# A change to a kernel

A Trainium2 kernel in raw Bass. Each change is traced through the code before it is run; then its result is given, and at the end why.

## The inputs

From the reference program:

~~~python
D_MODEL = 1024
BATCH = 1
SEQ = 2048
DEPTH = 2
GRID_W = 64
CTX_LEN = 256
HEAD_DIM = 64
ROPE_BASE = 10000.0
LN_EPS = 1e-5
A_HEADS = D_MODEL // 256
A_KV_HEADS = A_HEADS // 2
A_GROUP = A_HEADS // A_KV_HEADS
A_WIDTH = A_HEADS * HEAD_DIM
A_KV_WIDTH = A_KV_HEADS * HEAD_DIM
WINDOW = 128
B_HEADS = 3 * D_MODEL // 512
B_QK_DIM = 32
B_V_DIM = 2 * B_QK_DIM
B_QK_WIDTH = B_HEADS * 2 * B_QK_DIM
B_WIDTH = B_HEADS * B_V_DIM
Q_BLOCK = 128
C_HEADS = 3 * D_MODEL // 512
C_WIDTH = C_HEADS * HEAD_DIM
C_GATE_WIDTH = 2 * 2 * C_HEADS
CHUNK = 64
D_MIX = A_WIDTH + B_WIDTH + C_WIDTH
D_IN = 2 * A_WIDTH + 2 * A_KV_WIDTH + 2 * B_QK_WIDTH + 2 * B_WIDTH + 5 * C_WIDTH + C_GATE_WIDTH
ALPHA = (2 * DEPTH) ** 0.25
BETA = (8 * DEPTH) ** -0.25
kernel_name = "hymba_style_diffusion_hybrid_block"
_drawn_inputs = setup_inputs
def setup_inputs(seed: int = 0) -> dict:
    key = jax.random.key(seed)
    ks = jax.random.split(key, 16)
    def nrm(k, shape, s):
        return jax.random.normal(k, shape, jnp.float32) * s
    return {
        "x": nrm(ks[0], (BATCH, SEQ, D_MODEL), 1.0),
        "c": nrm(ks[1], (BATCH, D_MODEL), 1.0),
        "ctx": nrm(ks[2], (BATCH, CTX_LEN, D_MODEL), 1.0),
        "c_ctx": nrm(ks[3], (D_MODEL,), 1.0),
        "w_mod": nrm(ks[4], (DEPTH, D_MODEL, 3 * D_MODEL), 0.5 * D_MODEL ** -0.5),
        "b_mod": nrm(ks[5], (DEPTH, 3 * D_MODEL), 0.02),
        "w_in": nrm(ks[6], (DEPTH, D_MODEL, D_IN), D_MODEL ** -0.5),
        "attn_sink": nrm(ks[7], (DEPTH, A_HEADS), 0.5),
        "diff_lambda": nrm(ks[8], (DEPTH, 4, B_QK_DIM), 0.1),
        "diff_norm_g": 1.0 + nrm(ks[9], (DEPTH, B_V_DIM), 0.02),
        "mlstm_i_bias": nrm(ks[10], (DEPTH, 2, C_HEADS), 0.1),
        "mlstm_f_bias": jnp.linspace(3.0, 6.0, C_HEADS, dtype=jnp.float32) + nrm(ks[11], (DEPTH, 2, C_HEADS), 0.1),
        "mlstm_norm_g": 1.0 + nrm(ks[12], (DEPTH, C_WIDTH), 0.02),
        "w_out": nrm(ks[13], (DEPTH, D_MIX, D_MODEL), BETA * D_MIX ** -0.5),
        "ln_g": 1.0 + nrm(ks[14], (DEPTH, D_MODEL), 0.02),
        "ln_b": nrm(ks[15], (DEPTH, D_MODEL), 0.02),
    }
def setup_inputs(seed=0):
    import zlib
    import numpy as np
    out = dict(_drawn_inputs(seed))
    spreads = {}
    factors = {'ctx': 8.0,
     'c_ctx': 5.493,
     'b_mod': 8.0,
     'attn_sink': 64.0,
     'diff_lambda': 8.0,
     'diff_norm_g': 49.661,
     'mlstm_i_bias': 64.0,
     'mlstm_f_bias': 2.951,
     'mlstm_norm_g': 64.0}
    for name, (base, spread) in spreads.items():
        noise = np.random.default_rng([zlib.crc32(name.encode()), seed]).standard_normal(out[name].shape)
        drawn = base * np.exp(spread * noise) if base else spread * noise
        out[name] = jnp.asarray(drawn.astype(out[name].dtype))
    for name, factor in factors.items():
        out[name] = (out[name] * factor).astype(out[name].dtype)
    return out
~~~

## The kernel

This version passes the check below. Parts that the changes do not touch are left out, as marked.

~~~python
from contextlib import ExitStack
import numpy as np
import concourse.bass as bass
from concourse import mybir
F32 = mybir.dt.float32
BF16 = mybir.dt.bfloat16
ALU = mybir.AluOpType
ACT = mybir.ActivationFunctionType
AX = mybir.AxisListType
P = 128
DM = 1024
KT = DM // P
DEPTH = 2
SEQ, CTX = 2048, 256
TOK = SEQ + CTX
NT = TOK // P
NTL = SEQ // P
HD = 64
A_HEADS, A_KV = 4, 2
B_HEADS, B_QK = 6, 32
C_HEADS = 6
# ... lines 22 to 29 left out
TILES = 16
# ... lines 31 to 33 left out
class Chain:
    def __init__(self, eng, sem):
        self.eng, self.sem, self.base, self.n = eng, sem, 0, 0
    def turn(self, base):
# ... lines 38 to 60 left out
def modulation(k, l, names):
    nc, io, d, ps = k.nc, k.io, k.d, k.ps
    with ExitStack() as st:
        sb = k.buffers(st)
# ... lines 65 to 95 left out
        def _(dve):
            dve.wait_ge(b_ld, 16)
            for c in range(NC2):
                dve.wait_ge(done, c + 1)
                nc.vector.tensor_tensor(mod[:, c * W:(c + 1) * W], ps[0:2, c, 0:W],
                                        brow[:, c * W:(c + 1) * W], ALU.add).then_inc(added, 1)
            dve.wait_ge(cols_ld, 64)
            nc.vector.tensor_scalar(k.modc[:, 1, :, :], k.modc[:, 1, :, :], 1.0, None, ALU.add).then_inc(added, 1)
            dve.wait_ge(added, NC2 + 1)
def natural_project(k, l, hT, s, with_ctx):
    nc, io, d, ps = k.nc, k.io, k.d, k.ps
    with ExitStack() as st:
        sb = k.buffers(st)
# ... lines 109 to 115 left out
        turned, h_ready, kept = s["turned"], s["h_ready"], s["kept"]
# ... lines 117 to 120 left out
        def _(sp):
            sp.wait_ge(k.copied["x_copied"], 32)
            sp.wait_ge(k.copied["pad_st"], 64)
            for u in range(2):
                sp.sem_inc(n_st[u], 16)
# ... lines 126 to 128 left out
            def store(i, u, values=False):
# ... lines 130 to 133 left out
                sp.dma_start(d["nat"][bass.ds(i * (2 * P) + u * P, P), :], nt[:, u, :]).then_inc(n_st[u], 16)
            def store_va(i, u, row):
                sp.dma_start(d["va"][bass.ds(row, P), :], nt[:, u, 0:P]).then_inc(n_st[u], 16)
            with sp.Fori(0, PAIRS - 1) as i:
                for u in range(2):
                    sp.wait_ge(turned, 2 * i + (u + 1))
                    sp.dma_start(xt[:, u, :], d["x"][bass.ds(i * (2 * P) + (u + 2) * P, P), :]).then_inc(x_ld[u], 16)
# ... lines 141 to 148 left out
        def _(pe):
            pe.sem_inc(prod, HEAD)
            def turn(i, u, t):
                for j in range(KT):
                    tr = nc.tensor.transpose(ps[:, j // 4, (j % 4) * P:(j % 4 + 1) * P],
                                             xt[:, u, j * P:(j + 1) * P], k.ident[:])
                tr.then_inc(turned, 1)
# ... lines 156 to 186 left out
        def _(dve):
            dve.sem_inc(z_free, 3)
            def modulate(t, u, r):
                dve.wait_ge(turned, t + 1)
                dve.wait_ge(prod, 6 * t + 6)
                dve.wait_ge(kept, t + 1)
# ... lines 193 to 197 left out
            def gates(i, u):
# ... lines 199 to 225 left out
        def _(act):
            act.sem_inc(v_free, 3)
            def body(i, u):
# ... lines 229 to 236 left out
                nc.scalar.copy(nt[:, u, VB:SB], ps[:, 3, 0:CW]).then_inc(v_free, 1)
# ... lines 238 to 240 left out
                nc.scalar.copy(nt[:, u, VM:SC], ps[:, 5, 0:CW]).then_inc(v_free, 1)
# ... lines 242 to 245 left out
            def values(i, u):
                for n, (c, lo, w) in enumerate(((0, VA, P), (1, VB, CW), (3, VM, CW))):
                    act.wait_ge(prod, 12 * i + (3 * u + HEAD + n + 1))
                    nc.scalar.copy(nt[:, u, lo:lo + w], ps[:, 2 + c, 0:w]).then_inc(v_free, 1)
                act.wait_ge(v_free, 6 * i + (3 * u + 6))
                act.sem_inc(s["values_ready"], 1)
# ... lines 252 to 259 left out
        def _(pool):
            pool.sem_inc(kept, 2)
            with pool.Fori(0, PAIRS) as i:
                for u in range(2):
                    pool.wait_ge(h_ready, 2 * i + (u + 1))
                    nc.gpsimd.tensor_copy(hT[:, :, bass.ds(i * (2 * P) + u * P, P)], hs[:, u, :, :]).then_inc(kept, 1)
def transposed_project(k, l, hT, s, kinds, first, pairs, out):
    nc, io, d, ps = k.nc, k.io, k.d, k.ps
# ... lines 268 to 272 left out
    with ExitStack() as st:
        sb = k.buffers(st)
# ... lines 275 to 284 left out
        which = 1 if split else 0
        blocks = [(u, b) for u in range(2) for b in range(NB)]
        @block.sync
        def _(sp):
            for u in range(2):
                sp.sem_inc(o_st[u], 16 * parts)
# ... lines 291 to 299 left out
            def turn(i, more):
                for n, (u, b) in enumerate(blocks):
                    store(i, n, u, b)
                    if b == NB - 1 and more:
                        sp.wait_ge(prod, 2 * NB * i + NB * (u + 1))
                        sp.dma_start(wt[:, u, :, :], io["w_tr"][l, bass.ds(2 * i + (first + 2 + u), 1), :, :, :]
                                     .rearrange("o p k n -> p (o k) n")).then_inc(w_ld[u], 16)
            if pairs > 1:
                with sp.Fori(0, pairs - 1) as i:
                    turn(i, True)
            turn(pairs - 1, False)
            for u in range(2):
                sp.wait_ge(o_st[u], 16 * parts * (1 + NB * pairs))
        def loop(eng, body):
            if pairs > 1:
                with eng.Fori(0, pairs) as i:
# ... lines 316 to 341 left out
        def _(act):
            act.sem_inc(evac, NB)
            def body(i):
                for n, (u, b) in enumerate(blocks):
# ... lines 346 to 350 left out
                    else:
                        nc.scalar.copy(qs[:, n % 2, 0:w], ps[:, b, 0:w]).then_inc(evac, 1)
            loop(act, body)
        @block.vector
        def _(dve):
            link = Chain(dve, chain)
            steps = 3 * 2 * NB + R
            dve.sem_inc(rot_free, 2)
            dve.sem_inc(done, 2)
            if R:
                dve.wait_ge(tab_ld, 32)
            def body(i):
                link.turn(steps * i)
                r = 0
                for n, (u, b) in enumerate(blocks):
# ... lines 366 to 370 left out
                    if rope[u] and b < 4:
# ... lines 372 to 377 left out
                        if split:
                            link(nc.vector.tensor_tensor(t1[:, v, 0:w], t1[:, v, 0:w], t2[:, v, 0:w], ALU.add))
                            src = t1[:, v, 0:w]
                        else:
                            last = nc.vector.tensor_tensor(ob[:, v, 0, 0:w], t1[:, v, 0:w], t2[:, v, 0:w], ALU.add)
                    elif not split:
                        factor = 1.0 if rope[u] else kinds[u]
                        last = nc.vector.tensor_scalar(ob[:, v, 0, 0:w], src, factor, None, ALU.mult)
                    if split:
                        link(nc.vector.tensor_copy(ob[:, v, 0, 0:w], src))
                        link(nc.vector.tensor_tensor(t2[:, v, 0:w], src, ob[:, v, 0, 0:w], ALU.subtract))
                        link(nc.vector.tensor_copy(ob[:, v, 1, 0:w], t2[:, v, 0:w]))
                        last = nc.vector.tensor_tensor(ob[:, v, 2, 0:w], t2[:, v, 0:w], ob[:, v, 1, 0:w], ALU.subtract)
                    last.then_inc(done, 1)
                assert not split or link.n == steps
            loop(dve, body)
UNITS = 2 * C_HEADS
PAIRS_C = C_HEADS // 2
SV = HD + 1
PV = 2 * SV
KEY, INTER, UPDATE, FLOOR = range(4)
DIRS = ((0, 32), (32, 64))
def mlstm_gates(k, l, s, cols, knat, v1):
    nc, io, d, ps = k.nc, k.io, k.d, k.ps
    with ExitStack() as st:
# ... lines 403 to 425 stand in the diff
            sp.wait_ge(cleared, 1)
            for h in range(C_HEADS):
                sp.dma_start(v1[:, :, h, 0:HD], d["nat"][:, VM + h * HD:VM + (h + 1) * HD].rearrange("(c p) v -> p c v", p=P)
# ... lines 429 to 435 stand in the diff
            for way, (lo, _) in enumerate(DIRS):
                sp.dma_start(d["u"][6 * way:6 * way + 6, :], tmp[lo:lo + 6, :]).then_inc(row_st, 16)
                sp.dma_start(d["decay"][6 * way:6 * way + 6, :], decay[lo:lo + 6, :]).then_inc(row_st, 16)
            sp.wait_ge(row_st, 64)
            sp.wait_ge(v_ld, 16 * C_HEADS)
        @block.gpsimd
        def _(pool):
            nc.gpsimd.memset(v1[:], 1.0).then_inc(cleared, 1)
            pool.wait_ge(cleared, 1)
# ... lines 445 to 458 stand in the diff
            scan = nc.vector.tensor_tensor_scan
            scan(out=b[0:32, :], data0=keep[0:32, :], data1=logf[0:32, :], initial=0.0, op0=ALU.mult, op1=ALU.add)
            scan(out=b[32:64, ::-1], data0=keep[32:64, ::-1], data1=logf[32:64, ::-1], initial=0.0, op0=ALU.mult, op1=ALU.add)
            scan(out=m[32:64, ::-1], data0=logf[32:64, ::-1], data1=gi[32:64, ::-1], initial=0.0, op0=ALU.add, op1=ALU.max)
            link(scan(out=m[0:32, SEQ:TOK], data0=logf[0:32, SEQ:TOK], data1=gi[0:32, SEQ:TOK], initial=0.0,
                      op0=ALU.add, op1=ALU.max))
            link(scan(out=m[0:32, 0:SEQ], data0=logf[0:32, 0:SEQ], data1=gi[0:32, 0:SEQ],
                      initial=m[0:32, TOK - 1:TOK], op0=ALU.add, op1=ALU.max))
            chunks = lambda t: t.rearrange("r (c t) -> r c t", t=P)
            mc, bc = chunks(m[:]), chunks(b[:])
            nc.vector.tensor_tensor(tmp[:], b[:], m[:], ALU.subtract)
            nc.vector.tensor_tensor(stat[:, KEY, :], gi[:], b[:], ALU.subtract)
            nc.vector.memset(mprev[:], 0.0)
            nc.vector.tensor_tensor(delta[0:32, :], bc[0:32, :, P - 1], mc[0:32, :, P - 1], ALU.subtract)
            link(nc.vector.tensor_tensor(delta[32:64, :], bc[32:64, :, 0], mc[32:64, :, 0], ALU.subtract))
            nc.vector.tensor_copy(mprev[0:32, 1:NTL], mc[0:32, 0:NTL - 1, P - 1])
            nc.vector.tensor_copy(mprev[0:32, 0:1], mc[0:32, NT - 1, P - 1:P])
            nc.vector.tensor_copy(mprev[0:32, NTL + 1:NT], mc[0:32, NTL:NT - 1, P - 1])
            link(nc.vector.tensor_copy(mprev[32:64, 0:NT - 1], mc[32:64, 1:NT, 0]))
            wide = lambda t: t[:].unsqueeze(2).to_broadcast([64, NT, P])
            nc.vector.tensor_tensor(chunks(stat[:, INTER, :]), chunks(tmp[:]), wide(mprev), ALU.add)
            nc.vector.tensor_tensor(chunks(stat[:, UPDATE, :]), chunks(stat[:, KEY, :]), wide(delta), ALU.add)
            link(nc.vector.tensor_tensor(decay[:], delta[:], mprev[:], ALU.add))
            dve.wait_ge(act_s, 6)
# ... lines 483 to 495 stand in the diff
            link(nc.scalar.activation(stat[:, FLOOR, :], m[:], ACT.Exp, scale=-1.0))
            link(nc.scalar.activation(decay[:], decay[:], ACT.Exp))
            act.sem_inc(kept, 2)
            with act.Fori(0, NT // 2) as i:
# ... lines 500 to 520 stand in the diff
    with ExitStack() as st:
        sb = k.buffers(st)
        kw = sb("kw", [P, 2, 2, C_HEADS, HD])
        dec = sb("dec", [P, 2, PAIRS_C, NT])
        block = st.enter_context(nc.Block())
        d_ld, weighed, prod, stepped = s["d_ld"], s["weighed"], s["prod"], s["stepped"]
        head = [(NT - 2, NT - 1, NT - 1, NT - 2), (NT - 1, NT - 2, 0, NTL - 1)]
        def steps(eng, body):
            for n, c in enumerate(head):
                body(n, n % 2, *c)
            with eng.Fori(0, (NTL - 2) // 2) as i:
                for u in range(2):
                    body(2 * i + (2 + u), u, 2 * i + u, (NTL - 1 - u) - 2 * i, 2 * i + (u + 1), (NTL - 2 - u) - 2 * i)
            body(NTL, 0, NTL - 2, 1, NTL - 1, 0)
        @block.sync
        def _(sp):
            by_half = d["decay"].rearrange("(w p h) c -> h w p c", w=2, h=2)
            for h in range(2):
# ... lines 539 to 541 left out
        def _(pool):
            nc.gpsimd.memset(states[:, NT // 2:NTL, :, :, :], 0.0).then_inc(s["cleared3"], 1)
            def body(n, u, f, b, fn, bn):
                pool.wait_ge(prod, n + 1)
                for way, c in ((0, f), (1, b)):
                    op = nc.gpsimd.tensor_tensor(
                        kw[:, u, way, :, :], knat[:, bass.ds(c, 1), :].rearrange("p o (h e) -> p (o h) e", e=HD),
                        cols[:, bass.ds(c, 1), UPDATE, way * C_HEADS:(way + 1) * C_HEADS].rearrange("p o h -> p (o h)")
                        .unsqueeze(2).to_broadcast([P, C_HEADS, HD]), ALU.mult)
# ... lines 551 to 553 left out
        def _(pe):
            pe.sem_inc(prod, 2)
            def body(n, u, f, b, fn, bn):
                pe.wait_ge(weighed, n + 1)
                pe.wait_ge(stepped, n + 1)
                for way, c in ((0, f), (1, b)):
                    for p in range(PAIRS_C):
                        mm = nc.tensor.matmul(ps[:, 2 * u + way, p * PV:(p + 1) * PV],
                                              kw[:, u, way, 2 * p:2 * p + 2, :].rearrange("p h e -> p (h e)"),
                                              v1[:, bass.ds(c, 1), 2 * p:2 * p + 2, :].rearrange("p o h e -> p (o h e)"),
# ... lines 564 to 567 left out
        def _(dve):
            dve.sem_inc(stepped, 1)
            nc.vector.memset(states[:, 0:NT // 2, :, :, :], 0.0)
# ... lines 571 to 573 left out
            def body(n, u, f, b, fn, bn):
                dve.wait_ge(prod, n + 3)
                dve.wait_ge(stepped, n + 2)
                for way, c, cn in ((0, f, fn), (1, b, bn)):
                    for p in range(PAIRS_C):
                        for h in range(2):
                            half, at = slice(64 * h, 64 * h + 64), slice(h * SV, (h + 1) * SV)
                            state = lambda c: states[half, bass.ds(c, 1), way, p, at].rearrange("p o e -> p (o e)")
                            op = nc.vector.scalar_tensor_tensor(
                                out=state(cn), in0=state(c), scalar=dec[half, way, p, bass.ds(c, 1)],
                                in1=ps[half, 2 * u + way, p * PV + h * SV:p * PV + (h + 1) * SV],
                                op0=ALU.mult, op1=ALU.add)
                op.then_inc(stepped, 1)
            steps(dve, body)
def mlstm_outputs(k, l, s, cols, v1, states, with_ctx):
    nc, io, d, ps = k.nc, k.io, k.d, k.ps
    CHUNKS = NT if with_ctx else NTL
    with ExitStack() as st:
        sb = k.buffers(st)
        mask = sb("mask", [P, 2, P])
        kt = sb("kt", [P, 2, PAIRS_C, P])
        qt = sb("qt", [P, 2, PAIRS_C, P])
        qd = sb("qd", [P, 2, PAIRS_C, 2, P])
# ... lines 597 to 602 left out
        yt = sb("yt", [P, 2, C_HEADS * HD])
        block = st.enter_context(nc.Block())
        (m_ld, c_ld, y_st, cleared, logits, gated, scored, mixed, intra, inter, inter_free, chain, y_done) = (
# ... lines 606 to 609 left out
        def _(sp):
            sp.dma_start(mask[:], io["causal"]).then_inc(m_ld, 16)
            sp.wait_ge(cleared, 1)
            def load(c, u):
                span = bass.ds(c * P, P)
# ... lines 615 to 621 left out
            def store(c, u):
                sp.wait_ge(y_done, c + (1 + 2))
                sp.dma_start(d["y"][bass.ds(c * P, P), 640:DM], yt[:, u, :]).then_inc(y_st[u], 16)
            for u in range(2):
                sp.sem_inc(y_st[u], 16)
# ... lines 627 to 632 left out
            with sp.Fori(0, CHUNKS // 2 - 2) as i:
# ... lines 634 to 649 left out
        def _(pe):
            def score(c, u, turn):
                pe.wait_ge(c_ld[u], 16 * LOADS * turn + 16 * LOADS)
# ... lines 653 to 692 left out
        def _(dve):
            link = Chain(dve, chain)
            nc.vector.memset(qd[:], 0.0).then_inc(cleared, 1)
# ... lines 696 to 703 left out
            def finish(c, u):
                stat = lambda f, lo, hi: cols[:, bass.ds(c, 1), f, lo:hi].rearrange("p o n -> p (o n)")
# ... lines 706 to 708 left out
                for way in range(2):
                    lo = way * C_HEADS
                    nc.vector.tensor_tensor(
# ... lines 712 to 714 left out
                        .to_broadcast([P, PAIRS_C, 2, SV]), ALU.mult).then_inc(inter_free, 1)
# ... lines 716 to 735 left out
        def _(pool):
            pool.sem_inc(y_done, 2)
            pool.sem_inc(mixed, 4)
            pool.wait_ge(m_ld, 16)
            def logit(c, u, turn):
                pool.wait_ge(c_ld[u], 16 * LOADS * turn + 16 * LOADS)
                pool.wait_ge(mixed, 2 * c + 2)
                nc.gpsimd.tensor_tensor(gate[:, u, :, :].rearrange("p (w h) t -> p w h t", w=2),
                                        ur[:, u, :, :].rearrange("p (w h) t -> p w h t", w=2),
                                        mask[:].unsqueeze(2).to_broadcast([P, 2, C_HEADS, P]), ALU.add).then_inc(logits, 1)
            def add(c, u, turn):
                pool.wait_ge(chain, 5 * c + 5)
                pool.wait_ge(y_st[u], 16 * turn + 16)
                nc.gpsimd.tensor_tensor(yt[:, u, :].rearrange("p (h e) -> p h e", e=HD), both[:, u, 0:C_HEADS, :],
                                        both[:, u, C_HEADS:, :], ALU.add).then_inc(y_done, 1)
# ... lines 751 to 758 left out
def mlstm(k, l, s, with_ctx):
    with ExitStack() as st:
        sb = k.buffers(st)
        cols = sb("cols", [P, NT, 4, UNITS])
        v1 = sb("v1", [P, NT, C_HEADS, SV])
        knat = sb("knat", [P, NT, C_HEADS * HD])
# ... lines 765 to 768 left out
def window(k, l, s, with_ctx, ahead):
    nc, io, d, ps = k.nc, k.io, k.d, k.ps
# ... lines 771 to 773 left out
    with ExitStack() as st:
        sb = k.buffers(st)
# ... lines 776 to 789 left out
        c_ld, ld, v_ld, y_st, cleared, scored, maxed, chain, weighed, turned, ev_a, ev_d, summed, o_out, back, y_done = (
# ... lines 791 to 808 left out
        def _(sp):
# ... lines 810 to 813 left out
            sp.wait_ge(cleared, 1)
            def load(n, u, local):
                for g in range(A_KV):
                    sp.dma_start(qt[64 * g:64 * g + 64, u, 2 * g:2 * g + 2, :],
                                 d["qa"][g, :, bass.ds(n * P, P)].rearrange("(h e) t -> e h t", e=HD)).then_inc(ld[u], 16)
                if local:
                    sp.dma_start(kw[:, u, :], d["ka"][:, bass.ds(n * P, 3 * WIN)]).then_inc(ld[u], 16)
            def load_v(n, u):
                sp.dma_start(vw[:, u, :, :], d["va"][bass.ds(n * P, 3 * WIN), :].rearrange("(c p) v -> p c v", p=P)
                             ).then_inc(v_ld[u], 16)
# ... lines 824 to 829 left out
            def store(n, u):
                sp.wait_ge(y_done, n + 2)
                sp.dma_start(d["y"][bass.ds(n * P, P), 0:A_HEADS * HD], yt[:, u, :]).then_inc(y_st[u], 16)
            for u in range(2):
                sp.sem_inc(y_st[u], 16)
# ... lines 835 to 856 left out
        def _(pe):
            pe.sem_inc(summed, 2)
            pe.sem_inc(turned, 2)
# ... lines 860 to 872 left out
            def turn(n, g, nk, outputs=None, among=None):
# ... lines 874 to 876 left out
                for t in range(nk):
# ... lines 878 to 882 left out
                    for h in range(2):
                        tr = nc.tensor.transpose(ps[:, bank, at + h * P:at + (h + 1) * P],
                                                 pr[:, 2 * g + h, t * P:(t + 1) * P], k.ident[:])
                tr.then_inc(turned, 1)
                if nk == 2 and among:
                    among()
            def values(n, u, g, nk, loaded):
                pe.wait_ge(ev_a, 2 * n + (g + 2))
                pe.wait_ge(ev_d, 2 * n + (g + 2))
                if g == 0:
                    pe.wait_ge(o_out, n + 1)
                    if nk == 5:
                        pe.wait_ge(v_ld[u], loaded)
# ... lines 896 to 900 left out
            def turn_back(n):
                pe.wait_ge(y_done, n + 1)
                pe.wait_ge(o_out, n + 2)
                for h in range(2):
                    tr = nc.tensor.transpose(ps[:, 6, 256 + h * P:256 + (h + 1) * P], ot[:, h * P:(h + 1) * P], k.ident[:])
                tr.then_inc(back, 1)
# ... lines 907 to 917 left out
            def last(n, nk):
# ... lines 919 to 924 left out
        def _(act):
            act.sem_inc(ev_a, 1)
            act.sem_inc(weighed, 2)
            def weigh(n, u, h, nk):
                act.wait_ge(maxed, 4 * n + (h + 2))
                act.wait_ge(turned, 2 * n + (h // 2 + 1))
# ... lines 931 to 935 left out
            def move(n, g, nk):
                act.wait_ge(turned, 2 * n + (g + 3))
                act.wait_ge(summed, 2 * n + (g + 1))
                if nk == 5:
                    nc.scalar.copy(pt[:, g, 4, :], ps[:, 6, 0:256])
                    nc.scalar.copy(pt[:, g, 0:2, :].rearrange("p t q -> p (t q)"), ps[:, 4, :]).then_inc(ev_a, 1)
                else:
                    nc.scalar.copy(pt[:, g, 0, :], ps[:, 4, 0:256]).then_inc(ev_a, 1)
# ... lines 944 to 953 left out
        def _(dve):
            link = Chain(dve, chain)
            nc.vector.memset(qt[:], 0.0).then_inc(cleared, 1)
# ... lines 957 to 961 left out
            dve.sem_inc(ev_d, 1)
            for counter in (o_out, back, y_done):
                dve.sem_inc(counter, 1)
# ... lines 965 to 970 left out
            def move(n, g, nk):
                dve.wait_ge(turned, 2 * n + (g + 3))
# ... lines 973 to 1008 left out
            def last(n, nk):
# ... lines 1010 to 1045 left out
        sb = k.buffers(st)
# ... lines 1047 to 1067 left out
def differential(k, l, s, nlam):
    nc, io, d, ps = k.nc, k.io, k.d, k.ps
    MX, EX = len(MAX_PARTS), len(EXP_PARTS)
    with ExitStack() as st:
        sb = k.buffers(st)
# ... lines 1073 to 1085 left out
        s_ld, v_ld, y_st = s["s_ld"], s["v_ld"], s["y_st"]
        v_ready, cleared, scored, maxed, chain, act_chain, weighed, mixed, turned, evac, half_summed, summed, o_out, back, y_done = (
# ... lines 1088 to 1113 left out
        def _(sp):
# ... lines 1115 to 1118 left out
            def values(h, half):
                t0 = half * VHALF
                sp.dma_start(vt[:, t0:t0 + VHALF, :], d["nat"][t0 * P:(t0 + VHALF) * P, bass.ds(h * HD + VB, HD)]
                             .rearrange("(c p) v -> p c v", p=P)).then_inc(v_ld[half], 16)
# ... lines 1123 to 1126 left out
            for slot in range(2):
                sp.sem_inc(y_st[slot], 16)
                values(0, slot)
            stacks(0, 0)
            for half in range(2):
                sp.wait_ge(v_ld[half], 16)
                sp.sem_inc(v_ready[half], NG)
            sp.wait_ge(s_ld, 16 * STACK_LOADS)
            stacks(1, 1)
            for h in range(B_HEADS):
# ... lines 1137 to 1144 left out
                if more:
                    sp.wait_ge(summed, NG * (h + 1))
                    values(h + 1, 1)
                    for half in range(2):
                        sp.wait_ge(v_ld[half], 16 * (h + 2))
                        sp.sem_inc(v_ready[half], NG)
# ... lines 1151 to 1157 left out
        def _(pe):
            pe.wait_ge(cleared, 1)
# ... lines 1160 to 1170 left out
            def turn(n, v, pieces):
                for j in pieces:
# ... lines 1173 to 1178 left out
                    for t in range(nt):
                        tr = nc.tensor.transpose(ps[:, 5 + j % 2, t * P:(t + 1) * P],
                                                 pr[:, v, 0, (t0 + t) * P:(t0 + t + 1) * P], k.ident[:])
                    tr.then_inc(turned, 1)
# ... lines 1183 to 1197 left out
            def turn_back():
                for b in range(GB):
                    tr = nc.tensor.transpose(ps[:, 5, 256 + b * P:256 + (b + 1) * P], ot[:, b * P:(b + 1) * P], k.ident[:])
                tr.then_inc(back, 1)
# ... lines 1202 to 1235 left out
        def _(act):
            act.wait_ge(cleared, 1)
            act.sem_inc(weighed, EX)
            act.sem_inc(evac, 1)
            link = Chain(act, act_chain)
            def weigh(n, v, m, old):
                act.wait_ge(maxed, 2 * n + (m + 1))
                for e, (lo, hi, banks) in enumerate(EXP_PARTS):
                    if m == 0 and e == EX - 1 and old:
                        act.wait_ge(turned, 5 * (n - 2) + 5)
                    nc.scalar.activation(pr[:, v, m, lo:hi], row[:, lo:hi], ACT.Exp, bias=nm[:, v, m:m + 1],
                                         accum_out=sums[:, v, m, e:e + 1]).then_inc(weighed, 1)
            def move(n, at, j):
                t0, nt = PIECES[j]
                act.wait_ge(turned, 5 * n + (j + 1))
# ... lines 1251 to 1258 left out
            def body(h, hs, g, w, at):
                link.turn(w * ACT_STEPS - (ACT_MISSED if at.lead else 0))
                for b in at.blocks:
                    n, v, gr = UB * w + b, b % 2, b // 2
                    old, last = at.block(b - 2), at.block(b - 1)
# ... lines 1264 to 1294 left out
        def _(dve):
            link = Chain(dve, chain)
            for counter in (o_out, back):
                dve.sem_inc(counter, 1)
            nc.vector.memset(ot[:], 0.0)
            nc.vector.memset(recent[:], 1.0).then_inc(cleared, 1)
# ... lines 1301 to 1313 left out
            def mix(v, lo, hi):
                nc.vector.scalar_tensor_tensor(out=pr[:, v, 0, lo:hi], in0=pr[:, v, 1, lo:hi], scalar=cc[:, v, :],
                                               in1=pr[:, v, 0, lo:hi], op0=ALU.mult, op1=ALU.add).then_inc(mixed, 1)
# ... lines 1317 to 1337 left out
def differential_context(k, l, s, nlam):
    nc, io, d, ps = k.nc, k.io, k.d, k.ps
    QB = CTX // P
    with ExitStack() as st:
        sb = k.buffers(st)
# ... lines 1343 to 1352 left out
        s_ld, y_st, cleared, scored, chain, weighed, turned, summed, back = (
# ... lines 1354 to 1379 left out
        def _(pe):
            pe.wait_ge(cleared, 1)
            def body(h, u, i):
# ... lines 1383 to 1390 left out
                for t in range(QB):
                    for b in range(QB):
                        tr = nc.tensor.transpose(ps[:, 2, (2 * t + b) * P:(2 * t + b + 1) * P],
                                                 pr[:, b, 0, t * P:(t + 1) * P], k.ident[:])
                tr.then_inc(turned, 1)
# ... lines 1396 to 1400 left out
                for b in range(QB):
                    tr = nc.tensor.transpose(ps[:, 4, b * P:(b + 1) * P], ot[:, b * P:(b + 1) * P], k.ident[:])
                tr.then_inc(back, 1)
# ... lines 1404 to 1415 left out
        def _(dve):
            link = Chain(dve, chain)
            nc.vector.memset(ot[:], 0.0).then_inc(cleared, 1)
            def body(h, u, i):
# ... lines 1420 to 1431 left out
                dve.wait_ge(turned, h + 1)
# ... lines 1433 to 1442 left out
    sb = k.buffers(stack)
# ... lines 1444 to 1457 left out
def output(k, l, s, weights, w_ld, with_ctx):
    nc, io, d, ps = k.nc, k.io, k.d, k.ps
# ... lines 1460 to 1462 left out
    with ExitStack() as st:
        sb = k.buffers(st)
# ... lines 1465 to 1474 left out
        ld, x_ld, o_st, squared, steps, roots, ready, turned, moved, prod, taken, centred, done = (
# ... lines 1476 to 1490 left out
        def _(sp):
            def load_x(t, u):
                sp.dma_start(xt[:, u, :], d["x"][bass.ds(t * P, P), :]).then_inc(x_ld[u], 16)
# ... lines 1494 to 1499 left out
            def store(t, u):
                sp.wait_ge(done, t + 3)
                sp.dma_start(target[bass.ds(t * P, P), :], ot[:, u, :]).then_inc(o_st[u], 16)
            for u in range(2):
                sp.sem_inc(o_st[u], 16)
                load(u, u)
                load_x(u, u)
            def next_y(t, u):
                sp.wait_ge(turned, t)
# ... lines 1509 to 1526 left out
        def _(pe):
            pe.sem_inc(turned, 1)
            def turn(t, u):
                pe.wait_ge(ready, t + 1)
                pe.wait_ge(moved, t + 1)
                for j in range(KT):
                    tr = nc.tensor.transpose(ps[:, j // 4, (j % 4) * P:(j % 4 + 1) * P], yt[:, u, j * P:(j + 1) * P], k.ident[:])
                tr.then_inc(turned, 1)
            def product(t, u, more):
                pe.wait_ge(moved, t + 2)
                pe.wait_ge(taken, t + 1)
                for n in range(DM // W):
                    for j in range(KT):
                        if more and (n, j) == (1, KT // 2):
                            turn(t + 1, 1 - u)
# ... lines 1542 to 1544 left out
            def first():
                turn(0, 0)
# ... lines 1547 to 1551 left out
        def _(pool):
            pool.sem_inc(done, 2)
            pool.sem_inc(s["scaled"], 2)
            def after(t, u, i):
# ... lines 1556 to 1559 left out
                nc.gpsimd.tensor_tensor(ot[:, u, :], ot[:, u, :], lnb[:], ALU.add).then_inc(done, 1)
            tiles(pool, lambda: None, lambda t, u, i, r, more: after(t, u, i))
        @block.scalar
        def _(act):
            act.sem_inc(moved, 1)
            def before(t, u, i):
# ... lines 1566 to 1569 left out
                act.wait_ge(turned, t + 2)
                for n in range(2):
                    op = nc.scalar.copy(yT[:, u, 4 * n:4 * n + 4, :].rearrange("p k t -> p (k t)"), ps[:, n, :])
# ... lines 1573 to 1582 left out
        def _(dve):
            dve.sem_inc(taken, 2)
# ... lines 1585 to 1589 left out
            def before(t, u, i):
                dve.wait_ge(squared, t + 1)
                link(nc.vector.reduce_sum(ss[:, u, :], sq[:, u, :, :], AX.X))
                nc.vector.tensor_scalar(ss[:, u, :], ss[:, u, :], 1.0 / HD, EPS, ALU.mult, ALU.add).then_inc(s["summed"], 1)
# ... lines 1594 to 1599 left out
            def after(t, u, i, r):
# ... lines 1601 to 1605 left out
                dve.sem_inc(taken, 1)
                link(nc.vector.scalar_tensor_tensor(out=res[:, u, :], in0=xt[:, u, :], scalar=ALPHA, in1=res[:, u, :],
                                                    op0=ALU.mult, op1=ALU.add))
# ... lines 1609 to 1613 left out
                nc.vector.tensor_scalar(mv[:, u, 1:2], mv[:, u, 1:2], EPS, None, ALU.add).then_inc(s["varied"], 1)
# ... lines 1615 to 1621 left out
            def body(t, u, i, r, more):
                link.turn(PRE + (PRE + POST) * t if more else PRE * N + POST * (N - 1))
                if more:
                    before(t + 1, 1 - u, i + u)
                after(t, u, i, r)
                assert link.n == POST + (PRE if more else 0)
            tiles(dve, first, body)
def later_stages(k, l, with_ctx, stages):
    on = lambda name: stages is None or name in stages
    if on("b"):
        with ExitStack() as st:
            nlam = k.buffers(st)("nlam", [P, 1])
            s = k.semaphores(st, "diff", (
                "lam_ld", "lam_steps", "lam_exps", "s_ld", "cleared", "scored", "maxed",
                "chain", "act_chain", "weighed", "mixed", "turned", "evac", "half_summed", "summed", "o_out", "back",
                "y_done", "xy_st", "x_cleared", "x_scored", "x_chain", "x_weighed", "x_turned", "x_summed", "x_back"),
                {"v_ready": 2, "v_ld": 2, "y_st": 2, "xs_ld": 2})
            lambdas(k, l, s, nlam)
            differential(k, l, s, nlam)
            if with_ctx:
                differential_context(k, l, s, nlam)
# ... lines 1643 to 1649 stand in the diff
        w_ld = k.semaphores(both, "out_weights", ("w_ld",))["w_ld"]
        weights = output_weights(k, both)
        if on("a"):
            with ExitStack() as st:
                window(k, l, k.semaphores(st, "window", (
                    "c_ld", "cleared", "scored", "maxed", "chain", "weighed", "turned", "ev_a", "ev_d", "summed", "o_out",
                    "back", "y_done"), {"ld": 2, "v_ld": 2, "y_st": 2}), with_ctx,
                    lambda sp: load_output_weights(k, l, sp, weights, w_ld))
        if on("o"):
            with ExitStack() as st:
                output(k, l, k.semaphores(st, "out", (
                    "squared", "steps", "roots", "ready", "turned", "moved", "prod", "taken", "centred",
                    "done", "scaled", "gn_ready", "summed", "varied", "rooted"), {"ld": 2, "x_ld": 2, "o_st": 2}),
                    weights, w_ld, with_ctx)
def more_constants():
    keep = np.ones((64, TOK), np.float32)
    keep[0:32, 0::P] = 0.0
# ... lines 1667 to 1675 left out
def setup(k):
    nc, io, d = k.nc, k.io, k.d
    with ExitStack() as st:
        sb = k.buffers(st)
# ... lines 1680 to 1685 left out
        def _(sp):
            sp.dma_start(k.ident[:], io["ident"]).then_inc(i_ld, 16)
# ... lines 1688 to 1692 left out
            sp.wait_ge(k.copied["cleared"], 1)
# ... lines 1694 to 1698 left out
        def _(dve):
            nc.vector.memset(zero[:], 0.0).then_inc(k.copied["cleared"], 1)
# ... lines 1701 to 1705 left out
def layer(k, l, with_ctx, stages):
# ... lines 1707 to 1709 left out
    with ExitStack() as wide:
        hT = k.buffers(wide)("hT", [P, KT, TOK])
        with ExitStack() as st:
            natural_project(k, l, hT, k.semaphores(
                st, "nat", ("turned", "h_ready", "kept", "prod", "evac", "v_free", "z_free", "n_ready",
# ... lines 1715 to 1718 left out
        tk = lambda i, u, b, t0, w, ob: [(d["ka"][:, latent_row(t0):latent_row(t0) + w], ob[:, 0, :])] if u == 0 else \
            [(d["gates"][:, t0:t0 + w], ob[:, 0, :])]
        tb = lambda i, u, b, t0, w, ob: [
            (d["qkb"][u, bass.ds(4 * i, 4), part, :, t0:t0 + w], ob[:, part, :]) for part in range(3)]
        tc = lambda i, u, b, t0, w, ob: [(d["qkc"][u, bass.ds(i * P, P), t0:t0 + w], ob[:, 0, :])]
        for kinds, first, pairs, out_of in ((("rope_a", "rope_a"), 0, 1, ta), (("rope_a", 1.0), 2, 1, tk),
                                            (("rope_b", "rope_b"), 4, 3, tb), ((HD ** -0.5, 1.0), 10, 3, tc)):
            with ExitStack() as st:
                transposed_project(k, l, hT, k.semaphores(
                    st, "tr", ("tab_ld", "prod", "evac", "rot", "rot_free", "done", "chain"),
                    {"w_ld": 2, "o_st": 2}), kinds, first, pairs, out_of)
    later_stages(k, l, with_ctx, stages)
def program(nc, io, out, d, stages):
    with ExitStack() as stack:
        k = Core(nc, stack, io, d)
        k.out = out
        k.ps = stack.enter_context(nc.psum_tensor("ps", [P, 8, 512], F32))
        k.ident = stack.enter_context(nc.sbuf_tensor("ident_sb", [P, P], F32))
# ... lines 1737 to 1739 left out
        k.copied = k.semaphores(stack, "setup", ("x_copied", "pad_st", "cleared"))
        setup(k)
        if DEPTH > 1:
            with nc.Fori(0, DEPTH - 1) as l:
# ... lines 1744 to 1746 left out
def constants():
# ... lines 1748 to 1765 left out
    c = {"rope": np.stack([tables(HD), tables(B_QK)]), "perm": np.stack([rotation(HD), rotation(B_QK)]),
         "ident": np.eye(P, dtype=np.float32)}
    c.update(more_constants())
    return c
def lay_out(inputs):
# ... lines 1771 to 1783 left out
    tr = np.stack(tiles, 1).reshape(DEPTH, TILES, KT, P, P).transpose(0, 1, 3, 2, 4)
# ... lines 1785 to 1807 left out
~~~

## The check

Each version is built for the chip and then run in the instruction-level simulator with its race detector on. The run must end, and the outputs must be finite and agree with the reference within bounds. A version can fail by a data race, a semaphore race, a deadlock, NaN or inf, wrong values, a read of memory that it has not written, or a refusal by the build. The simulator fills memory that was never written with NaN and refuses most reads of bytes that still belong to an earlier tile.

## Change 1, to the kernel above

~~~diff
--- before.py
+++ after.py
@@ -403,23 +403,23 @@
         sb = k.buffers(st)
         gi, gf, keep, tmp, logf, b, m = (sb(n, [64, TOK]) for n in ("gi", "gf", "keep", "tmp", "logf", "b", "m"))
         stat = sb("stat", [64, 4, TOK])
-        turn = sb("turn", [64, 2, 4, P])
+        turn = sb("turn", [P, 2, 4, P])
         ib, fb = sb("ib", [64, 1]), sb("fb", [64, 1])
         mprev, delta, decay = (sb(n, [64, NT]) for n in ("mprev", "delta", "decay"))
         kc = sb("kc", [P, 2, PAIRS_C, P])
         block = st.enter_context(nc.Block())
         cleared, g_ld, v_ld, k_ld, dve_s, act_s, row_st = (
             s[n] for n in ("cleared", "g_ld", "v_ld", "k_ld", "gate_steps", "gate_exps", "row_st"))
-        staged, turned, kept = s["staged"], s["turned"], s["kept"]
+        staged, turned, kept, k_turned, k_kept = s["staged"], s["turned"], s["kept"], s["k_turned"], s["k_kept"]
         @block.sync
         def _(sp):
+            sp.wait_ge(dve_s, 1)
+            sp.dma_start(gf[:], d["gates"][64:P, :]).then_inc(g_ld, 16)
             for u in range(2):
                 sp.dma_start(kc[:, u, :, :], d["qkc"][1, :, u * P:(u + 1) * P].rearrange("(c p) t -> p c t", p=P)
                              ).then_inc(k_ld[u], 16)
+            sp.dma_start(gi[:], d["gates"][0:64, :]).then_inc(g_ld, 16)
             sp.dma_start(keep[:], io["keep"]).then_inc(g_ld, 16)
-            sp.dma_start(gi[:], d["gates"][0:64, :]).then_inc(g_ld, 16)
-            sp.dma_start(gf[:], d["gates"][64:P, :]).then_inc(g_ld, 16)
-            sp.wait_ge(dve_s, 1)
             for way, (lo, _) in enumerate(DIRS):
                 sp.dma_start(ib[lo:lo + 6, :], io["i_bias"][l, way, :].unsqueeze(1)).then_inc(g_ld, 16)
                 sp.dma_start(fb[lo:lo + 6, :], io["f_bias"][l, way, :].unsqueeze(1)).then_inc(g_ld, 16)
@@ -429,7 +429,7 @@
                              ).then_inc(v_ld, 16)
             with sp.Fori(0, NT // 2 - 1) as i:
                 for u in range(2):
-                    sp.wait_ge(turned, 2 * i + (u + 3))
+                    sp.wait_ge(k_turned, 2 * i + (u + 1))
                     sp.dma_start(kc[:, u, :, :], d["qkc"][1, :, bass.ds(i * (2 * P) + (2 + u) * P, P)].rearrange("(c p) t -> p c t", p=P)
                                  ).then_inc(k_ld[u], 16)
             sp.wait_ge(act_s, 6)
@@ -445,14 +445,14 @@
         @block.vector
         def _(dve):
             link = Chain(dve, dve_s)
-            for t in (ib, fb):
-                last = nc.vector.memset(t[:], 0.0)
+            for t in (ib[:], fb[:], turn[64:P, :, :, :]):
+                last = nc.vector.memset(t, 0.0)
             link(last)
             dve.wait_ge(g_ld, 16 * 7)
-            link(nc.vector.tensor_scalar(gi[:], gi[:], ib[:], None, ALU.add))
             link(nc.vector.tensor_scalar(gf[:], gf[:], fb[:], None, ALU.add))
             link(nc.vector.scalar_tensor_tensor(out=tmp[:], in0=gf[:], scalar=-1.0, in1=gf[:],
                                                 op0=ALU.mult, op1=ALU.max))
+            link(nc.vector.tensor_scalar(gi[:], gi[:], ib[:], None, ALU.add))
             dve.wait_ge(act_s, 2)
             link(nc.vector.scalar_tensor_tensor(out=logf[:], in0=gf[:], scalar=0.0, in1=tmp[:],
                                                 op0=ALU.min, op1=ALU.subtract))
@@ -483,13 +483,19 @@
             with dve.Fori(0, NT // 2) as i:
                 for u in range(2):
                     dve.wait_ge(turned, 2 * i + (u + 1))
-                    nc.vector.tensor_copy(turn[:, u, :, :], stat[:, :, bass.ds(i * (2 * P) + u * P, P)]).then_inc(staged, 1)
+                    nc.vector.tensor_copy(turn[0:64, u, :, :], stat[:, :, bass.ds(i * (2 * P) + u * P, P)]).then_inc(staged, 1)
         @block.scalar
         def _(act):
             link = Chain(act, act_s)
-            act.wait_ge(dve_s, 4)
+            act.wait_ge(dve_s, 3)
             link(nc.scalar.activation(tmp[:], tmp[:], ACT.Exp, scale=-1.0))
             link(nc.scalar.activation(tmp[:], tmp[:], ACT.Ln, bias=1.0))
+            act.sem_inc(k_kept, 2)
+            with act.Fori(0, NT // 2) as i:
+                for u in range(2):
+                    act.wait_ge(k_turned, 2 * i + (u + 1))
+                    nc.scalar.copy(knat[:, bass.ds(2 * i + u, 1), :].rearrange("p o c -> p (o c)"),
+                                   ps[:, 2 + u, 0:PAIRS_C * P]).then_inc(k_kept, 1)
             act.wait_ge(dve_s, 10)
             link(nc.scalar.activation(stat[:, INTER, :], stat[:, INTER, :], ACT.Exp))
             link(nc.scalar.activation(stat[:, UPDATE, :], stat[:, UPDATE, :], ACT.Exp))
@@ -500,21 +506,24 @@
                 for u in range(2):
                     act.wait_ge(turned, 2 * i + (u + 3))
                     nc.scalar.copy(cols[:, bass.ds(2 * i + u, 1), :, :].rearrange("p o f (w h) -> p (o f) w h", w=2),
-                                   ps[:, u, 0:256].rearrange("p (f w h) -> p f w h", f=4, w=2)[:, :, :, 0:C_HEADS])
-                    nc.scalar.copy(knat[:, bass.ds(2 * i + u, 1), :].rearrange("p o c -> p (o c)"),
-                                   ps[:, 2 + u, 0:PAIRS_C * P]).then_inc(kept, 1)
+                                   ps[:, u, :].rearrange("p (f w h) -> p f w h", f=4, w=4)[:, :, 0:2, 0:C_HEADS]
+                                   ).then_inc(kept, 1)
         @block.tensor
         def _(pe):
             pe.sem_inc(turned, 2)
             with pe.Fori(0, NT // 2) as i:
                 for u in range(2):
                     pe.wait_ge(k_ld[u], 16 * i + 16)
+                    pe.wait_ge(k_kept, 2 * i + (u + 1))
+                    for p in range(PAIRS_C):
+                        tr = nc.tensor.transpose(ps[:, 2 + u, p * P:(p + 1) * P], kc[:, u, p, :], k.ident[:])
+                    tr.then_inc(k_turned, 1)
+            with pe.Fori(0, NT // 2) as i:
+                for u in range(2):
                     pe.wait_ge(kept, 2 * i + (u + 1))
                     pe.wait_ge(staged, 2 * i + (u + 1))
-                    for p in range(PAIRS_C):
-                        nc.tensor.transpose(ps[:, 2 + u, p * P:(p + 1) * P], kc[:, u, p, :], k.ident[:])
                     for f in range(4):
-                        tr = nc.tensor.transpose(ps[:, u, f * 64:(f + 1) * 64], turn[:, u, f, :], k.ident[0:64, 0:64])
+                        tr = nc.tensor.transpose(ps[:, u, f * P:(f + 1) * P], turn[:, u, f, :], k.ident[:])
                     tr.then_inc(turned, 1)
 def mlstm_states(k, l, s, cols, knat, v1, states):
     nc, io, d, ps = k.nc, k.io, k.d, k.ps
@@ -1643,7 +1652,7 @@
     if on("c"):
         with ExitStack() as st:
             mlstm(k, l, k.semaphores(st, "mlstm", (
-                "cleared", "g_ld", "v_ld", "gate_steps", "gate_exps", "row_st", "staged", "turned", "kept",
+                "cleared", "g_ld", "v_ld", "gate_steps", "gate_exps", "row_st", "staged", "turned", "kept", "k_turned", "k_kept",
                 "d_ld", "weighed", "prod", "stepped", "m_ld", "cleared2", "cleared3", "logits", "gated", "scored", "mixed",
                 "intra", "inter", "inter_free", "den_steps", "y_done"), {"k_ld": 2, "c_ld": 2, "y_st": 2}), with_ctx)
     with ExitStack() as both:
~~~

### Trace

1. The diff in order.
 - `turn` goes from 64 to 128 partitions, with the same bytes per partition.
 - The names `k_turned` and `k_kept` are added.
 - SP waits `dve_s` 1 first, then loads `gf`, `kc`, `gi`, `keep` and the biases.
 - The SP refill of `kc` waits `k_turned >= 2i+u+1`.
 - DVE also clears `turn[64:P]`, and the `gi` bias add moves after the `tmp` op.
 - The DVE staging copy writes `turn[0:64, ...]`.
 - ACT waits `dve_s` 3 and gets its own loop for `knat` (banks 2, 3). The `cols` copy reads a whole bank (0, 1) with w=4 and carries `kept`.
 - PE is split into a key loop and a stat loop. Stat transposes are 128 wide.
 - The semaphore list gains two names.

2. `g_ld`. The increments are `gf`, `gi`, `keep` (3) plus two biases per direction (4), so 7·16 = 112. DVE's `dve.wait_ge(g_ld, 16 * 7)` is the full total, so no partial arrival can meet it. The moved `sp.wait_ge(dve_s, 1)` depends only on three memsets, which wait for nothing. The bias loads still follow it.

3. Are the clears of `ib` and `fb` covered by one increment? The increment sits on the `turn` memset, the last of three on the DVE queue. VectorE is strict FIFO, and the DRAIN holds the next op until the pipe empties. The bias DMAs start only after `dve_s` 1, which sits on a later op than both clears. That closes the order of memset before DMA.

4. `dve_s` counts. Clears 1, `gf` 2, `tmp` 3, `gi` 4, `logf` 5, the two linked `m` scans 6 and 7, `delta` 8, `mprev` 9, `decay` 10. Chain's body is partly left out; its use shows one count per link. ACT's `act.wait_ge(dve_s, 3)` therefore means that `tmp` holds |gf|. Does ACT rewriting `tmp` meet the DVE `gi` add? That add touches only `gi` and `ib`. DVE reads `tmp` for `logf` after `act_s` 2 (Exp 1, Ln 2). The scans read `gi` after count 4 and the `logf` link. `act.wait_ge(dve_s, 10)` still names the last link.

5. `act_s` counts. Exp 1, Ln 2, INTER 3, UPDATE 4, FLOOR 5, decay 6. The new copies increment `k_kept` only, so the waits for 6 on SP and DVE keep their meaning.

6. Key loop, chunk n = 2i+u, NT = 18.
 - PE waits `k_kept >= n+1`, and ACT presets 2. Chunks 0 and 1 run on the preset. Chunk 2 needs 3, meaning chunk 0 has been copied from bank 2. Chunk 17 needs 18, meaning copies 0 to 15, and chunk 15 used the same bank 3. ACT copies in order, so no copy of a bank is open when PE writes it.
 - ACT waits `k_turned >= n+1` with no preset. Chunk 0 needs 1, chunk 17 needs 18, and PE gives 18 in all. The increment is on the last of three transposes, and the Trainium skill's TensorE page says matmuls complete in program order.

7. `kc` refill. SP at i=0, u=0 waits `k_turned` 1, so chunk 0 has been read before chunk 2 lands in slot 0. The last trip, i=7, u=1, waits 16 (chunk 15 read) and loads chunk 17. The old `+3` belonged to `turned` with its preset of 2; the new counter has none, so `+1` is the matching number. PE waits `k_ld[u] >= 16i+16`. A slot's second load is issued only after the first was consumed, so two loads of one slot never share the count in flight.

8. Is there a cycle? ACT's key loop stands before `dve_s` 10 and before `act_s` 3 to 6. It needs PE, which needs `k_ld` from SP. SP's path to the refill loop waits `cleared` from Pool and `k_turned`; its `act_s` 6 wait comes after the loop. The `k_kept` preset needs `act_s` 2, which needs `dve_s` 3, which needs `g_ld` 112, all issued by SP before the refill loop. Up to `dve_s` 10, DVE needs of ACT only `act_s` 2. Every edge points backward, so none closes.

9. Stat loop.
 - DVE waits `turned >= n+1` with preset 2, so slot u is free once chunk n-2 has been transposed.
 - PE waits `staged >= n+1` and `kept >= n+1`, with `kept` preset 2 by ACT after `decay`.
 - ACT waits `turned >= n+3`. Chunk 0: 3. Chunk 17: 20 = 2+18.
 - `kept` now sits on the `cols` copy, the only reader of banks 0 and 1. The `knat` copy has left this loop, and with it any need for `kept` to cover banks 2 and 3.

10. Does PE read unwritten bytes? `turn[:, u, f, :]` now covers partitions 64 to 127. These are cleared for both u and all f by `turn[64:P, :, :, :]`, start 64 with 64 partitions. PE reads them after `staged`, which DVE increments after linking past that clear. The staging copy touches only 0:64, so the zeros stay. Partitions 64 to 127 land in columns 64 to 127 of each block, which the `cols` copy leaves out.

11. Layout. Output is f·128 to (f+1)·128, so 4·128 = 512 fp32, one bank exactly. Splitting 512 as f=4, w=4 gives h=32. w=0 holds rows 0–31 and w=1 rows 32–63, matching `DIRS` starts 0 and 32; `0:2` and `0:C_HEADS` give [P, 4, 2, 6]. The destination is [P, 4, 2, 6] from 12 units. The input has three free dims with steps 128, 32, 1; with the partition that fits the four pairs of an operand. ScalarE may read PSUM.

12. Bank collisions. PE may enter the stat loop on banks 0 and 1 while ACT still copies bank 2 or 3; in fact `staged` needs `act_s` 6, after those copies. ACT on bank u against PE on 1-u is separate.

13. Ends and names. `knat`'s last copies precede ACT's later exps and `cols` copies on one queue. What the block end orders is not printed, but the last `cols` copies rest on it as well. Both new names are in the list passed to `mlstm`; that list totals 27 singles plus 6, far under 256. `knat` columns come from the same `p*P` blocks as before, so its values keep their place.

14. Weighing. No count, bank, shape or first read is found open. The riskiest new access is PE's read of `turn` partitions 64–127, closed by the `turn[64:P, :, :, :]` memset under `link(last)`. Next is the `kc` refill, closed by `k_turned` at 2i+u+1. The forecast is that the version will pass; the doubt left is in unprinted Chain and block-end code.

Verdict before the run: it passes the check (chance of passing: 90 in 100).

### Result

The version passed the check.

## Why change 1 passed

A near version was refused by the build:

~~~text
ValueError: I-8648 (InstTensorCopy): ins[0], tensor 'ps', is in PSUM, which the Pool engine (nc.gpsimd) cannot read or write, and the compiler refuses it. Issue this instruction on nc.vector or nc.scalar, or give it a tensor in SBUF
  line 1654, in later_stages: mlstm(k, l, k.semaphores(st, "mlstm", (
  line 774, in mlstm: mlstm_gates(k, l, s, cols, knat, v1)
  line 441, in mlstm_gates: @block.gpsimd
  line 449, in _: nc.gpsimd.tensor_copy(knat[:, bass.ds(2 * i + u, 1), :].rearrange("p o c -> p (o c)"),
~~~

From that version to this one (the hunks that bear on the fault; 4 others are left out):

~~~diff
--- before.py
+++ after.py
@@ -443,15 +443,9 @@
             nc.gpsimd.memset(v1[:], 1.0).then_inc(cleared, 1)
             pool.wait_ge(cleared, 1)
-            pool.sem_inc(k_kept, 2)
-            with pool.Fori(0, NT // 2) as i:
-                for u in range(2):
-                    pool.wait_ge(k_turned, 2 * i + (u + 1))
-                    nc.gpsimd.tensor_copy(knat[:, bass.ds(2 * i + u, 1), :].rearrange("p o c -> p (o c)"),
-                                          ps[:, 2 + u, 0:PAIRS_C * P]).then_inc(k_kept, 1)
         @block.vector
         def _(dve):
             link = Chain(dve, dve_s)
-            for t in (ib, fb):
-                last = nc.vector.memset(t[:], 0.0)
+            for t in (ib[:], fb[:], turn[64:P, :, :, :]):
+                last = nc.vector.memset(t, 0.0)
             link(last)
             dve.wait_ge(g_ld, 16 * 7)
@@ -497,4 +491,10 @@
             link(nc.scalar.activation(tmp[:], tmp[:], ACT.Exp, scale=-1.0))
             link(nc.scalar.activation(tmp[:], tmp[:], ACT.Ln, bias=1.0))
+            act.sem_inc(k_kept, 2)
+            with act.Fori(0, NT // 2) as i:
+                for u in range(2):
+                    act.wait_ge(k_turned, 2 * i + (u + 1))
+                    nc.scalar.copy(knat[:, bass.ds(2 * i + u, 1), :].rearrange("p o c -> p (o c)"),
+                                   ps[:, 2 + u, 0:PAIRS_C * P]).then_inc(k_kept, 1)
             act.wait_ge(dve_s, 10)
             link(nc.scalar.activation(stat[:, INTER, :], stat[:, INTER, :], ACT.Exp))
~~~

The split needed a new loop for the `knat` evacuation. The key transposes land in `ps[:, 2 + u, ...]`, which is PSUM, and their copy now has its own loop and counter. Which engine runs that loop was the easy place to break.

The near version put it on Pool: `nc.gpsimd.tensor_copy(knat[...], ps[:, 2 + u, 0:PAIRS_C * P])`. The build refused it, naming `ins[0]`, tensor `ps`, as PSUM that Pool cannot read or write. The Trainium skill's PSUM page gives the same rule. This version runs `nc.scalar.copy` on the same source; ScalarE may read PSUM.

The handshake holds there. ACT presets `k_kept` to 2, so PE's chunk 2 needs 3, one copy out of bank 2. Chunk 17 needs 18, so the copies through chunk 15 are done. The loop stands after the two `tmp` activations, whose `dve_s` 3 and `g_ld` 112 depend on nothing from the key loop, so no cycle forms.

The widened transposes read `turn` partitions 64 to 127, which `turn[64:P, :, :, :]` in the memset loop fills. The near version never ran, so its message supports only the engine rule; the effect of leaving out that memset is not run.

On a chip. No chip run of this version is shown, and a pass in the simulator leaves that open.

The trace in hindsight. The forecast was right. Steps 6 and 8 decide the `knat` loop. Step 11's "ScalarE may read PSUM" supplies the engine rule, but is said of the `cols` copy; step 6 never applies it to `knat`.

Step 3 is false in its ground: "the DRAIN holds the next op until the pipe empties". The vector page says a next op that is not held starts earlier, and that DRAIN is no data-visibility fence. By that page's model the `turn` memset is held, because its output starts in quadrant 2 after `fb` in quadrant 0.

Steps 4, 5 and 8 rest on Chain, whose body is left out. Step 13 leaves the block end open. The pass settles both doubts for the simulator only.

To carry over. When the evacuation of a PSUM bank is moved into its own loop, check first that the new engine may read PSUM (Pool may not), then recount the new counter's preset and its place among that engine's other waits.
